# A change to a kernel

A Trainium2 kernel in Tile. Each change is traced through the code before it is run; then its result is given, and at the end why.

## The inputs

From the reference program:

~~~python
D_MODEL = 1024
BATCH = 1
SEQ = 1024
DEPTH = 2
CHUNK = 64
N_MIXERS = 2
N_MLSTM = (DEPTH + 1) // 2
N_DIFF = DEPTH // 2
M_HEADS = 4
M_DK = D_MODEL // M_HEADS
M_DV = D_MODEL // M_HEADS
M_CONV = 4
M_IN_COLS = 2 * M_HEADS * M_DK + 2 * M_HEADS * M_DV + 2 * M_HEADS
D_HEADS = 8
D_HD = D_MODEL // (2 * D_HEADS)
D_VD = 2 * D_HD
D_IN_COLS = 3 * D_HEADS * D_VD
Q_BLOCK = 128
REL_BUCKETS = 32
REL_MAX_DIST = 128
D_FF = 2816
FFN_CONV = 3
LN_EPS = 1e-5
DEEPNORM_ALPHA = (2.0 * DEPTH) ** 0.25
DEEPNORM_BETA = (8.0 * DEPTH) ** -0.25
kernel_name = "hybrid_mlstm_diffattn_convffn_trunk"
_drawn_inputs = setup_inputs
def setup_inputs(seed: int = 0) -> dict:
    key = jax.random.key(seed)
    ks = jax.random.split(key, 24)
    f32 = jnp.float32
    nrm = lambda k, shape, s: jax.random.normal(k, shape, f32) * s
    D = D_MODEL
    b_i = nrm(ks[7], (N_MLSTM, M_HEADS), 0.1)
    b_f = jnp.linspace(3.0, 6.0, M_HEADS, dtype=f32)[None, :] + nrm(ks[8], (N_MLSTM, M_HEADS), 0.1)
    return {
        "x": nrm(ks[0], (BATCH, SEQ, D), 1.0),
        "c": nrm(ks[1], (BATCH, D), 1.0),
        "w_ada": nrm(ks[2], (DEPTH, D, 6 * D), 0.1 * D ** -0.5),
        "b_ada": nrm(ks[3], (DEPTH, 6 * D), 0.02),
        "ln_g": 1.0 + nrm(ks[4], (DEPTH, 2, D), 0.02),
        "ln_b": nrm(ks[5], (DEPTH, 2, D), 0.02),
        "m_w_in": nrm(ks[6], (N_MLSTM, D, M_IN_COLS), D ** -0.5),
        "m_b_gate": jnp.concatenate([b_i, b_f], axis=-1),
        "m_conv_w": nrm(ks[9], (N_MLSTM, M_CONV, 2 * M_HEADS * M_DK), M_CONV ** -0.5),
        "m_conv_b": nrm(ks[10], (N_MLSTM, 2 * M_HEADS * M_DK), 0.02),
        "m_norm_g": 1.0 + nrm(ks[11], (N_MLSTM, M_HEADS * M_DV), 0.02),
        "m_w_out": nrm(ks[12], (N_MLSTM, M_HEADS * M_DV, D), DEEPNORM_BETA * (M_HEADS * M_DV) ** -0.5),
        "d_w_in": nrm(ks[13], (N_DIFF, D, D_IN_COLS), D ** -0.5),
        "d_lambda": nrm(ks[14], (N_DIFF, 4, D_HD), 0.1),
        "d_norm_g": 1.0 + nrm(ks[15], (N_DIFF, D_HEADS * D_VD), 0.02),
        "d_w_out": nrm(ks[16], (N_DIFF, D_HEADS * D_VD, D), DEEPNORM_BETA * (D_HEADS * D_VD) ** -0.5),
        "rel_bias": nrm(ks[17], (REL_BUCKETS, D_HEADS), 0.3),
        "f_w_up": nrm(ks[18], (DEPTH, D, 2 * D_FF), D ** -0.5),
        "f_conv_w": nrm(ks[19], (DEPTH, FFN_CONV, 2 * D_FF), FFN_CONV ** -0.5),
        "f_conv_b": nrm(ks[20], (DEPTH, 2 * D_FF), 0.02),
        "f_w_down": nrm(ks[21], (DEPTH, D_FF, D), DEEPNORM_BETA * D_FF ** -0.5),
    }
def setup_inputs(seed=0):
    import zlib
    import numpy as np
    out = dict(_drawn_inputs(seed))
    spreads = {}
    factors = {'m_conv_b': 8.0, 'm_norm_g': 8.0, 'd_norm_g': 8.0, 'f_conv_b': 5.935}
    for name, (base, spread) in spreads.items():
        noise = np.random.default_rng([zlib.crc32(name.encode()), seed]).standard_normal(out[name].shape)
        drawn = base * np.exp(spread * noise) if base else spread * noise
        out[name] = __import__('jax').numpy.asarray(drawn.astype(out[name].dtype))
    for name, factor in factors.items():
        out[name] = (out[name] * factor).astype(out[name].dtype)
    return out
~~~

## The kernel

This version passes the check below. Parts that the changes do not touch are left out, as marked.

~~~python
import math
from contextlib import ExitStack, contextmanager
import numpy as np
import concourse.bacc as bacc
import concourse.bass as bass
import concourse.tile as tile
from concourse import mybir
from concourse.bass_utils import run_bass_kernel_spmd
F32 = mybir.dt.float32
F32R = mybir.dt.float32r
AF = mybir.ActivationFunctionType
ALU = mybir.AluOpType
AX = mybir.AxisListType
PSUM = bass.MemoryType.PSUM
DRAM = bass.MemoryType.DRAM
P = 128
D = 1024
S = 1024
KT = D // P
NT = S // P
HALF = 512
MH = 4
DH = 8
HD = 64
DFF = 2816
NPAIR = DFF // P
GROUPS = (3, 3, 3, 3, 3, 3, 4)
EPS = 1e-5
ALPHA = 4.0 ** 0.25
LAMBDA_INIT = 0.8 - 0.6 * math.exp(-0.3)
NEG = -1e30
LEAD = 4
C_LNG = 0
C_LNB = 32
C_MN = 64
C_DN = 72
C_MCB = 80
C_MCW = 96
C_F = 160
C_ADA = 512
C_END = 608
K_ID = 0
K_U = 128
K_MASK = 256
K_OH = 384
K_END = 768
class Trunk:
    def __init__(self, ctx, tc, a, out, upto=99, dbg=None):
        self.ctx, self.tc, self.nc, self.a, self.out = ctx, tc, tc.nc, a, out
        self.upto, self.dbg = upto, dbg
        pool = lambda name, **kw: ctx.enter_context(tc.tile_pool(name=name, **kw))
        self.cp = pool("const", bufs=1)
        self.up = self.zp = pool("u", bufs=2 * KT + NT)
        self.rp = pool("raw", bufs=3)
        self.wa = pool("wa", bufs=8)
        self.wb = None
        self.sp = pool("small", bufs=4)
        self.dp = pool("dram", bufs=1, space=DRAM)
        self.big = pool("big", bufs=2, space=PSUM)
        self.sm = pool("sm", bufs=2, space=PSUM)
        self.units = []
        self.ready = {}
        self.tail = self.last = None
        self.emitted = 0
    def bank(self, tag="b"):
        t = self.sm.tile([P, HALF], F32, tag=tag, name="bank")
        return t
    def bigbank(self):
        t = self.big.tile([P, 2 * HALF], F32, tag="big", name="big")
        return t
    def raw(self):
        t = self.rp.tile([P, D], F32, tag="raw", name="raw")
        return t
    def col(self, w=8, bufs=4, tag=None):
        t = self.sp.tile([P, w], F32, tag=tag or f"col{w}", name="col", bufs=bufs)
        return t
    def add(self, src, fold=None):
        self.units.append((src, fold))
        return len(self.units) - 1
    def _emit_unit(self, i):
        nc = self.nc
        src, fold = self.units[i]
        raw = self.raw()
        n = src.shape[-1]
        nc.sync.dma_start(out=raw[:, :n], in_=src)
        if fold is not None:
            fold(raw)
        wp = self.wa
        if self.wb is not None and i <= self.wb_last:
            self.wb_count += 1
            if self.wb_count % 5 == 0:
                wp = self.wb
        hi = wp.tile([P, D], F32R, tag="w", name="whi")
        lo = wp.tile([P, D], F32R, tag="w", name="wlo")
        nc.scalar.copy(hi[:, :n], raw[:, :n])
        nc.vector.tensor_sub(lo[:, :n], raw[:, :n], hi[:, :n].bitcast(F32))
        self.ready[i] = (hi, lo)
    def get(self, i):
        last = min(i + LEAD, self.limit)
        while self.emitted <= last:
            self._emit_unit(self.emitted)
            self.emitted += 1
        return self.ready[i]
    def mm(self, out, lhsT, rhs, start=True, stop=True, **kw):
        self.last = self.nc.tensor.matmul(out, lhsT=lhsT, rhs=rhs, start=start, stop=stop, **kw).ins
    def tr(self, out, in_, idn=None):
        self.last = self.nc.tensor.transpose(out, in_, self.idn if idn is None else idn).ins
    @contextmanager
    def queued(self):
        if self.tail is None:
            yield
        else:
            with self.tc.issue_after(self.tail):
                yield
        self.tail = self.last
    def take(self, fill, us):
        with self.queued():
            while us > 0:
                cost = next(fill, None)
                if cost is None:
                    return
                us -= cost
    def mm3(self, out, ahi, alo, bhi, blo, first, last):
        self.mm(out, ahi, bhi, first, False)
        self.mm(out, ahi, blo, False, False)
        self.mm(out, alo, bhi, False, last)
    def proj_cols(self, out, unit, half):
        for _ in self.col_steps(out, unit, half):
            pass
    def proj_steps(self, out, units, per, width, tt):
        for k in range(KT):
            self.proj_rows(out, units, per, width, tt, range(k, k + 1))
            yield 0.65 * width / HALF
    def col_steps(self, out, unit, half):
        hi, lo = unit
        sl = slice(half * HALF, (half + 1) * HALF)
        for k in range(KT):
            c = slice(k * P, (k + 1) * P)
            self.mm3(out, hi[:, c], lo[:, c], self.uhi[k][:, sl], self.ulo[k][:, sl], k == 0, k == KT - 1)
            yield 0.65
    def proj_rows(self, out, units, per, width, tt, ks=range(KT)):
        t = slice(tt * P, (tt + 1) * P)
        for k in ks:
            hi, lo = units[k // per]
            c = slice((k % per) * width, (k % per + 1) * width)
            self.mm3(out, self.uhi[k][:, t], self.ulo[k][:, t], hi[:, c], lo[:, c], k == 0, k == KT - 1)
    def constants(self):
        nc, a, cp = self.nc, self.a, self.cp
        self.ct = cp.tile([P, K_OH], F32, name="ct")
        self.pp = cp.tile([P, C_END], F32, name="pp")
        self.cvec = cp.tile([P, KT], F32, name="cvec")
        self.csrep = self.up.tile([P, KT, 32], F32, tag="u", name="csrep")
        self.bg = cp.tile([P, 8], F32, name="bg")
        nc.scalar.dma_start(out=self.cvec, in_=a["cvec"])
        nc.scalar.dma_start(out=self.ct, in_=a["ct"][:, :K_OH])
        nc.scalar.dma_start(out=self.pp, in_=a["pp"])
        nc.scalar.dma_start(out=self.bg, in_=a["bg"].broadcast_to([P, 8]))
        self.mhalf = cp.tile([P, 8], F32, name="mhalf")
        nc.vector.memset(self.mhalf, -0.5)
        self.idn = self.ct[:, K_ID:K_ID + P]
        self.ones = cp.tile([P, P], F32, name="ones")
        nc.vector.memset(self.ones, 1.0)
        self.cs = cs = cp.tile([P, KT], F32, name="cs")
        nc.scalar.activation(cs, self.cvec, AF.Silu)
        nc.vector.tensor_copy(self.csrep, cs.unsqueeze(2).broadcast_to([P, KT, 32]))
        self.ad0 = self.up.tile([P, 2, HALF], F32, tag="u", name="ad0")[0:64]
        for ch in range(2):
            for jj in range(2):
                nc.scalar.dma_start(out=self.ad0[32 * ch:32 * ch + 32, jj, :], in_=a["bada"][0, ch, :, jj * HALF:(jj + 1) * HALF].broadcast_to([32, HALF]))
        self.adac = [cp.tile([P, 4, KT], F32, name=f"adac{l}") for l in range(2)]
        self.gb = {}
    def ada_vector(self, layer, n, pool):
        nc = self.nc
        acc = pool.tile([P, D], F32, tag="acc", name="acc", bufs=1)
        for k in range(KT):
            raw = self.raw()
            nc.sync.dma_start(out=raw, in_=self.a["ada"][layer, n, k])
            if k == 0:
                nc.vector.tensor_scalar(acc, raw, self.cs[:, 0:1], None, op0=ALU.mult)
            else:
                nc.vector.scalar_tensor_tensor(acc, raw, self.cs[:, k:k + 1], acc, op0=ALU.mult, op1=ALU.add)
        if n in (2, 5):
            row = self.raw()
            nc.sync.dma_start(out=row, in_=self.a["bada"][layer, n].broadcast_to([P, D]))
            gb = self.cp.tile([P, D], F32, tag="gb", name="gb", bufs=2)
            for half in range(2):
                sl = slice(half * HALF, (half + 1) * HALF)
                ps = self.bank()
                self.mm(ps, self.ones, acc[:, sl])
                nc.vector.scalar_tensor_tensor(gb[:, sl], ps, 1.0, row[:, sl], op0=ALU.add, op1=ALU.add)
            self.gb[(layer, n // 3)] = gb
        else:
            dst = self.adac[layer][:, {0: 0, 1: 1, 3: 2, 4: 3}[n], :]
            for half in range(2):
                ps = self.bank()
                for b in range(4):
                    k = 4 * half + b
                    self.tr(ps[:, b * P:(b + 1) * P], acc[:, k * P:(k + 1) * P])
                d = dst[:, 4 * half:4 * half + 4]
                nc.vector.tensor_reduce(d, ps.rearrange("p (b k) -> p b k", b=4), axis=AX.X, op=ALU.add)
            nc.vector.tensor_add(dst, dst, self.pp[:, C_ADA + 48 * layer + 8 * n:C_ADA + 48 * layer + 8 * n + 8])
    def ada_first(self, jj):
        nc = self.nc
        ps = self.bank()
        for k in range(KT):
            raw = self.raw()
            nc.sync.dma_start(out=raw, in_=self.a["ada0"][jj, k])
            for ch in range(2):
                nc.tensor.matmul(ps[32 * ch:32 * ch + 32, :], lhsT=self.csrep[:, k, :], rhs=raw[:, ch * HALF:(ch + 1) * HALF],
                                 start=k == 0, stop=k == KT - 1, tile_position=(0, 32 * ch))
        ad = self.ad0[:, jj, :]
# ... lines 212 to 219 left out
    def first_u(self, jj):
        if jj == 0:
            self.new_u()
            self.s0 = self.cp.tile([P, KT], F32, name="s0")
        self.ada_first(jj)
        for k in range(4 * jj, 4 * jj + 4):
            t = self.up.tile([P, S], F32, tag="u", name="xt")
            self.nc.sync.dma_start(out=t, in_=self.a["xT"][k])
            self.split_u(t, k, slice(0, S), self.s0, self.adac[0][:, 0, :], t)
    def new_u(self):
        self.uhi, self.ulo = [], []
        for k in range(KT):
            hi = self.up.tile([P, S], F32R, tag="u", name="uhi")
            lo = self.up.tile([P, S], F32R, tag="u", name="ulo")
            self.uhi.append(hi)
            self.ulo.append(lo)
    def affine(self, ln, layer, which):
        nc = self.nc
        sh, sc = self.adac[layer][:, 2 * which, :], self.adac[layer][:, 2 * which + 1, :]
        s = self.cp.tile([P, KT], F32, tag="as", name="as", bufs=2)
        nc.vector.tensor_scalar(s, sc, 1.0, None, op0=ALU.add)
        if ln is None:
            return s, sh
        g = self.pp[:, C_LNG + 8 * ln:C_LNG + 8 * ln + 8]
        b = self.pp[:, C_LNB + 8 * ln:C_LNB + 8 * ln + 8]
        t = self.cp.tile([P, KT], F32, tag="ab", name="ab", bufs=2)
        nc.vector.tensor_mul(t, s, b)
# ... lines 247 to 249 left out
    def split_u(self, src, k, cols, s, b, tmp):
        nc = self.nc
        hi, lo = self.uhi[k][:, cols], self.ulo[k][:, cols]
        nc.scalar.activation(tmp, src, AF.Identity, bias=b[:, k:k + 1], scale=s[:, k:k + 1])
        nc.scalar.copy(hi, tmp)
        nc.vector.tensor_sub(lo, tmp, hi.bitcast(F32))
    def norm_tile(self, z):
        nc = self.nc
        st = self.sp.tile([P, 2, 6], F32, tag="bst", name="st", bufs=3)
        mv = self.col(2, tag="mv")
        rs = self.col(2, tag="rs")
        for h in range(2):
            nc.vector.bn_stats(st[:, h, :], z[:, h * HALF:(h + 1) * HALF])
        nc.vector.bn_aggr(mv, st.rearrange("p a b -> p (a b)"))
        nc.vector.tensor_scalar(rs[:, 1:2], mv[:, 1:2], EPS, None, op0=ALU.add)
        nc.gpsimd.tensor_tensor(rs[:, 0:1], rs[:, 1:2], self.mhalf[:, 0:1], op=ALU.pow)
        nc.vector.scalar_tensor_tensor(rs[:, 1:2], mv[:, 0:1], -1.0, rs[:, 0:1], op0=ALU.mult, op1=ALU.mult)
        nc.scalar.activation(z, z, AF.Identity, bias=rs[:, 1:2], scale=rs[:, 0:1])
    def ln_rows(self, pool, ln):
        g = pool.tile([P, D], F32, tag="lnrow", name="lng", bufs=2)
        b = pool.tile([P, D], F32, tag="lnrow", name="lnb", bufs=2)
        self.nc.scalar.dma_start(out=g, in_=self.a["lng"][ln:ln + 1].broadcast_to([P, D]))
        self.nc.scalar.dma_start(out=b, in_=self.a["lnb"][ln:ln + 1].broadcast_to([P, D]))
        return g, b
    def norm_to_u(self, zs, ln, layer, which, pool, tag):
        nc = self.nc
        s, b = self.affine(ln, layer, which)
        self.new_u()
        for t0, n in ((0, 4), (4, 2), (6, 2)):
            for tt in range(t0, t0 + n):
                self.norm_tile(zs[tt])
            for k in range(KT):
                ps = self.bank("ab"[k % 2])
                for i in range(n):
                    self.tr(ps[:, i * P:(i + 1) * P], zs[t0 + i][:, k * P:(k + 1) * P])
                tmp = pool.tile([P, HALF], F32, tag=tag, name="utmp", bufs=4)
                self.split_u(ps[:, :n * P], k, slice(t0 * P, (t0 + n) * P), s, b, tmp[:, :n * P])
    def finish_norm(self, zs, rows, dst=None):
        nc = self.nc
        g, b = rows
        def step(tt):
            nc.vector.tensor_mul(zs[tt], zs[tt], g)
            nc.vector.tensor_add(zs[tt], zs[tt], b)
            if dst is not None:
                nc.sync.dma_start(out=dst[tt * P:(tt + 1) * P, :], in_=zs[tt])
        return [lambda tt=tt: step(tt) for tt in range(NT)]
    def mix_turn(self, tt, part, src):
        nc = self.nc
        hot = self.up.tile([P, 2 * HALF], F32R, tag="u", name="hot")
        ps = self.bank()
        for i in range(4):
            self.tr(ps[:, i * P:(i + 1) * P], src(tt, 4 * part + i))
        nc.scalar.copy(hot[:, :HALF], ps)
        nc.vector.tensor_sub(hot[:, HALF:], ps, hot[:, :HALF].bitcast(F32))
        return hot
    def mix_out(self, part, first, src, zs, load=None):
        nc = self.nc
        hot = self.mix_turn(0, part, src)
        yield 0.44
        units = [self.get(first + i) for i in range(4)]
        for tt in range(NT):
            cur = hot
            if tt < NT - 1:
                hot = self.mix_turn(tt + 1, part, src)
                yield 0.44
            if part == 0:
                z = self.zp.tile([P, D], F32, tag="u", name="z")
                zs[tt] = z
                nc.sync.dma_start(out=z, in_=load[tt * P:(tt + 1) * P, :])
            z = zs[tt]
            for half in range(2):
                po = self.bank("a")
                sl = slice(half * HALF, (half + 1) * HALF)
                for i in range(4):
                    hi, lo = units[i]
                    c = slice(i * P, (i + 1) * P)
                    self.mm3(po, cur[:, c], cur[:, HALF + i * P:HALF + (i + 1) * P], hi[:, sl], lo[:, sl], i == 0, i == 3)
                    if i < 3:
                        yield 0.65
                if part == 0:
                    nc.vector.scalar_tensor_tensor(z[:, sl], z[:, sl], ALPHA, po, op0=ALU.mult, op1=ALU.add)
                else:
                    nc.vector.tensor_add(z[:, sl], z[:, sl], po)
                yield 0.65
    def fold_out(self, layer, ncol, kt):
        def f(raw):
            self.nc.vector.scalar_tensor_tensor(raw, raw, ncol[:, kt:kt + 1], self.gb[(layer, 0)], op0=ALU.mult, op1=ALU.mult)
        return f
    def mlstm(self, layer):
        nc, a, tc = self.nc, self.a, self.tc
        with tc.tile_pool(name="m", bufs=1, reuse_waits="tile") as mp:
# ... lines 341 to 343 left out
            gt = mp.tile([P, NT, 8], F32, name="gt")
            def vo_steps(h):
                units = [self.get(self.ix["vo", h, i]) for i in range(4)]
                for tt in range(NT):
                    ps = self.bank("a")
                    yield from self.proj_steps(ps, units, 2, 512, tt)
                    if tt % 4 == 0:
                        vt = mp.tile([P, 4, 258], F32, tag="v", name="v", bufs=4)
                        nc.vector.memset(vt[:, :, 256:258], 1.0)
                        v[h, tt // 4] = vt
                    nc.vector.tensor_copy(v[h, tt // 4][:, tt % 4, :256], ps[:, :256])
                    p = h // 2
                    if h % 2 == 0 and tt % 2 == 0:
                        oh[p, tt // 2] = self.zp.tile([P, 2, HALF], F32, tag="u", name="oh")
                    nc.scalar.activation(oh[p, tt // 2][:, tt % 2, (h % 2) * 256:(h % 2) * 256 + 256], ps[:, 256:], AF.Sigmoid)
            def qk_phase(h):
                for w in range(2):
                    for j in range(2):
                        unit = self.get(self.ix["qk", h, w, j])
                        ch = w * 8 + h * 2 + j
                        ps = self.bigbank()
                        for half in range(2):
                            self.proj_cols(ps[:, half * HALF:(half + 1) * HALF], unit, half)
                        t = mp.tile([P, S], F32, tag="qk", name="qk", bufs=5)
                        wc = lambda tap: self.pp[:, C_MCW + tap * 16 + ch:C_MCW + tap * 16 + ch + 1]
                        nc.scalar.activation(t, ps, AF.Identity, bias=self.pp[:, C_MCB + ch:C_MCB + ch + 1], scale=wc(3))
                        for d in range(1, 4):
                            nc.vector.scalar_tensor_tensor(t[:, d:], ps[:, :S - d], wc(3 - d), t[:, d:], op0=ALU.mult, op1=ALU.add)
                        nc.scalar.activation(t, t, AF.Silu)
                        qk[h, w, j] = t
            def gates():
                ig, fg = gt[:, :, 0:4], gt[:, :, 4:8]
                v3 = lambda t: t.rearrange("p (c h) -> p c h", h=4)
                lf = mp.tile([P, 32], F32, name="lf")
                t1 = mp.tile([P, 32], F32, name="t1")
# ... lines 379 to 388 left out
                atok = mp.tile([P, 32], F32, name="atok")
                btok = mp.tile([P, 32], F32, name="btok")
# ... lines 391 to 394 left out
                cm = mp.tile([32, P], F32, name="cm")
# ... lines 396 to 398 left out
                rw = mp.tile([1, 64], F32, name="rw")
                nc.vector.tensor_copy(rw[:, 0:32], b2[0:1, P:P + 32])
                nc.vector.tensor_copy(rw[:, 32:64], b1[0:1, 32:64])
                mpv = mp.tile([1, 36 + 32], F32, name="mpv")
# ... lines 403 to 410 left out
                mb = mp.tile([P, 68], F32, name="mb")
                nc.vector.tensor_copy(mb, b3[:, 0:68])
                mc = mp.tile([32, 1], F32, name="mc")
# ... lines 414 to 419 left out
                e4 = mp.tile([P, 4, 32], F32, name="e4")
# ... lines 421 to 427 left out
            def decay_weights(h, atok):
                wt = mp.tile([P, NT, P], F32, tag="wt", name="wt", bufs=1)
                src = bass.AP(tensor=self.mscr.tensor, offset=self.mscr.offset + h * P, ap=[[0, P], [4 * P, NT], [1, P]])
                nc.sync.dma_start(out=wt, in_=src)
                ac = atok.rearrange("p (c h) -> p c h", h=4)[:, :, h:h + 1].broadcast_to([P, NT, P])
                nc.vector.tensor_tensor(wt, ac, wt, op=ALU.subtract)
                mk = self.ct[:, K_MASK:K_MASK + P].unsqueeze(1).broadcast_to([P, NT, P])
                nc.vector.tensor_tensor(wt, wt, mk, op=ALU.min)
                nc.scalar.activation(wt, wt, AF.Exp)
                return wt
            def scores(h, c, wt, e4):
                t = slice(c * P, (c + 1) * P)
                n = c * 4 + h
                k = [qk[h, 1, j] for j in range(2)]
                b1 = self.bank()
                for j in range(2):
                    self.mm(b1[:, 0:P], k[j][:, t], qk[h, 0, j][:, t], j == 0, j == 1)
                at = mp.tile([P, P], F32, tag="at", name="at", bufs=2)
                nc.vector.scalar_tensor_tensor(at, b1[:, 0:P], 1.0 / 16.0, wt[:, c, :], op0=ALU.mult, op1=ALU.mult)
                if c == NT - 1:
                    return at, None
                b2 = self.bank()
                for j in range(2):
                    self.tr(b2[:, j * P:(j + 1) * P], k[j][:, t])
                kw = mp.tile([P, 256], F32, tag="kw", name="kw", bufs=2)
                nc.scalar.activation(kw, b2[:, :256], AF.Identity, scale=e4[:, 2, n:n + 1])
                return at, kw
            def inner(h, c, at, kw, e4, cst):
                t = slice(c * P, (c + 1) * P)
                n = c * 4 + h
                vv = v[h, c // 4][:, c % 4, :257]
                pn = self.bigbank()
                self.mm(pn[:, :257], at, vv)
                num = mp.tile([P, 257], F32, tag="num", name="num", bufs=2)
                if c:
                    for j in range(2):
                        self.mm(pn[:, HALF:HALF + 257], qk[h, 0, j][:, t], cst[:, j, :257], j == 0, j == 1)
                    nc.scalar.activation(num, pn[:, HALF:HALF + 257], AF.Identity, scale=e4[:, 0, n:n + 1])
                    nc.vector.tensor_add(num, num, pn[:, :257])
                else:
                    nc.vector.tensor_copy(num, pn[:, :257])
                if kw is not None:
                    pc = self.bigbank()
                    for j in range(2):
                        self.mm(pc[:, j * HALF:j * HALF + 257], kw[:, j * P:(j + 1) * P], vv)
                    pcv = pc.rearrange("p (j e) -> p j e", j=2)[:, :, :257]
                    new = mp.tile([P, 2, 258], F32, tag="cst", name="cst", bufs=2)
                    if c:
                        nc.vector.scalar_tensor_tensor(new[:, :, :257], cst[:, :, :257], e4[:, 3, n:n + 1], pcv, op0=ALU.mult, op1=ALU.add)
                    else:
                        nc.vector.tensor_copy(new[:, :, :257], pcv)
                    cst = new
                w = self.col(4, tag="iw")
                junk = mp.tile([P, 256], mybir.dt.bfloat16, tag="junk", name="junk", bufs=1)
                nc.scalar.activation(junk, num[:, :256], AF.Square, accum_out=w[:, 0:1])
                nc.vector.tensor_scalar(w[:, 1:2], num[:, 256:257], -1.0, e4[:, 1, n:n + 1], op0=ALU.mult, op1=ALU.max)
                nc.vector.tensor_tensor(w[:, 1:2], w[:, 1:2], num[:, 256:257], op=ALU.max)
                nc.vector.reciprocal(w[:, 1:2], w[:, 1:2])
                nc.vector.tensor_scalar(w[:, 2:3], w[:, 1:2], w[:, 1:2], 1.0 / 256.0, op0=ALU.mult, op1=ALU.mult)
                nc.vector.tensor_scalar(w[:, 2:3], w[:, 2:3], w[:, 0:1], EPS, op0=ALU.mult, op1=ALU.add)
                nc.gpsimd.tensor_tensor(w[:, 2:3], w[:, 2:3], self.mhalf[:, 0:1], op=ALU.pow)
                nc.vector.tensor_mul(w[:, 3:4], w[:, 1:2], w[:, 2:3])
                o = oh[h // 2, c // 2][:, c % 2, (h % 2) * 256:(h % 2) * 256 + 256]
                nc.vector.scalar_tensor_tensor(o, num[:, :256], w[:, 3:4], o, op0=ALU.mult, op1=ALU.mult)
                return cst
# ... lines 493 to 495 left out
            big = [self.bigbank() for _ in range(2)]
            acc = [big[i // 2][:, i % 2 * HALF:i % 2 * HALF + 264] for i in range(4)]
            acc += [self.bank("a")[:, :264] for _ in range(2)] + [self.bank("b")[:, :264]]
            for tt in range(7):
                self.proj_rows(acc[tt], vg, 3, 264, tt, range(0, 4))
            self.first_u(1)
            for tt in range(NT):
                if tt < 7:
                    ps = acc[tt]
                    self.proj_rows(ps, vg, 3, 264, tt, range(4, 8))
                else:
# ... lines 507 to 509 left out
                if tt % 4 == 0:
                    vt = mp.tile([P, 4, 258], F32, tag="v", name="v", bufs=4)
# ... lines 512 to 515 left out
            for tt in range(NT):
                ps = self.bank("a")
                self.proj_rows(ps[:, :256], og, 4, 256, tt)
                if tt % 2 == 0:
                    oht = self.zp.tile([P, 2, HALF], F32, tag="u", name="oh0")
                    oh[0, tt // 2] = oht
                nc.scalar.activation(oh[0, tt // 2][:, tt % 2, 0:256], ps[:, :256], AF.Sigmoid)
            atok, e4 = gates()
            qk_phase(0)
            zs = [None] * NT
            src = lambda tt, kt: oh[kt // 4, tt // 2][:, tt % 2, (kt % 4) * P:(kt % 4 + 1) * P]
            ada = [(2,), (3, 4), (5,), ()]
            for h in range(MH):
                wt = decay_weights(h, atok)
                cst = None
                if h < MH - 1:
                    fill = vo_steps(h + 1)
                else:
                    fill = self.mix_out(0, self.ix["mo", 0], src, zs, a["x"])
                for n in ada[h]:
                    self.ada_vector(0, n, mp)
                for c in range(NT):
                    self.take(fill, 7.0 if c == 0 else 2.2)
                    with self.queued():
                        at, kw = scores(h, c, wt, e4)
                    self.take(fill, 2.2)
                    with self.queued():
                        cst = inner(h, c, at, kw, e4, cst)
                self.take(fill, 1e9)
                if h < MH - 1:
                    qk_phase(h + 1)
            self.take(self.mix_out(1, self.ix["mo", 4], src, zs), 1e9)
        return zs
    def ffn(self, layer, zs, fp, fillers, steps):
        nc = self.nc
        act = {}
        def up(i):
            ys = []
            for part in range(2):
                unit = self.get(self.ix["up", layer, i, part])
                ch = part * NPAIR + i
                ps = self.bigbank()
                for half in range(2):
                    self.proj_cols(ps[:, half * HALF:(half + 1) * HALF], unit, half)
                y = fp.tile([P, S], F32, tag="y", name="y", bufs=4)
                base = C_F + layer * 176
                wc = lambda tap: self.pp[:, base + tap * 44 + ch:base + tap * 44 + ch + 1]
                nc.scalar.activation(y, ps, AF.Identity, bias=self.pp[:, base + 132 + ch:base + 132 + ch + 1], scale=wc(2))
                for d in range(1, 3):
                    nc.vector.scalar_tensor_tensor(y[:, d:], ps[:, :S - d], wc(2 - d), y[:, d:], op0=ALU.mult, op1=ALU.add)
                ys.append(y)
            ya, yg = ys
            nc.scalar.activation(yg, yg, AF.Gelu)
            nc.vector.tensor_mul(ya, ya, yg)
            hi = fp.tile([P, S], F32R, tag="act", name="ahi", bufs=8)
            lo = fp.tile([P, S], F32R, tag="act", name="alo", bufs=8)
            nc.scalar.copy(hi, ya)
            nc.vector.tensor_sub(lo, ya, hi.bitcast(F32))
            act[i] = (hi, lo)
        def down(members, first):
            units = [self.get(self.ix["dn", layer, i]) for i in members]
            for tt in range(NT):
                t = slice(tt * P, (tt + 1) * P)
                for half in range(2):
                    sl = slice(half * HALF, (half + 1) * HALF)
                    ps = self.bank("ab"[half])
                    for n, i in enumerate(members):
                        hi, lo = act[i]
                        whi, wlo = units[n]
                        self.mm3(ps, hi[:, t], lo[:, t], whi[:, sl], wlo[:, sl], n == 0, n == len(members) - 1)
                    z = zs[tt][:, sl]
                    if first:
                        nc.vector.scalar_tensor_tensor(z, z, ALPHA, ps, op0=ALU.mult, op1=ALU.add)
                    else:
                        nc.vector.tensor_add(z, z, ps)
        pending, i, first = None, 0, True
        for gi, g in enumerate(GROUPS):
            members = list(range(i, i + g))
            i += g
            for n, m in enumerate(members):
                up(m)
                for _ in range(min(3, len(steps))):
                    steps.pop(0)()
                if n == 0 and pending is not None:
                    down(pending, first)
                    first = False
            pending = members
            if gi < len(fillers):
                fillers[gi]()
        down(pending, first)
    def rel_bias(self, pool):
        nc = self.nc
        oneh = self.raw()
        tb = self.raw()
        nc.scalar.dma_start(out=oneh[0:32, :384], in_=self.a["ct"][0:32, K_OH:K_END])
        nc.scalar.dma_start(out=tb[0:32, :8], in_=self.a["table"])
        for h in range(DH):
            nc.vector.tensor_copy(tb[0:32, 128:256], tb[0:32, h:h + 1].broadcast_to([32, P]))
            ps = self.bank()
            nc.tensor.matmul(ps[:, :384], lhsT=tb[0:32, 128:256], rhs=oneh[0:32, :384], start=True, stop=True)
            nc.vector.tensor_copy(tb[:, 512:896], ps[:, :384])
            nc.sync.dma_start(out=self.tscr[h], in_=tb[:, 512:896])
    def lam(self):
        nc = self.nc
        t = self.raw()
        nc.scalar.dma_start(out=t[:, :256], in_=self.a["lam"].broadcast_to([P, 256]))
        v = t[:, :256].rearrange("p (a b d) -> p a b d", a=2, b=2)
        nc.vector.tensor_tensor(t[:, 256:384].rearrange("p (a d) -> p a d", a=2), v[:, :, 0, :], v[:, :, 1, :], op=ALU.mult)
        e = self.cp.tile([P, 2], F32, name="lame")
        nc.vector.tensor_reduce(e, t[:, 256:384].rearrange("p (a d) -> p a d", a=2), axis=AX.X, op=ALU.add)
        nc.scalar.activation(e, e, AF.Exp)
        self.nlam = self.cp.tile([P, 1], F32, name="nlam")
        nc.vector.tensor_scalar(self.nlam, e[:, 1:2], -LAMBDA_INIT, e[:, 0:1], op0=ALU.add, op1=ALU.subtract)
    def attention(self, layer, load):
        nc, a, tc = self.nc, self.a, self.tc
        zs = [None] * NT
        with tc.tile_pool(name="d", bufs=1, reuse_waits="tile") as dpool:
            dn = dpool.tile([P, KT], F32, name="dn")
            nc.vector.tensor_scalar(dn, self.pp[:, C_DN:C_DN + 8], 1.0 - LAMBDA_INIT, None, op0=ALU.mult)
            self.dncol = dn
            v, oo, st = {}, {}, {}
            def v_steps(pr, tt):
                if tt % 4 == 0:
                    vt = dpool.tile([P, 4, 256], F32, tag="v", name="v", bufs=4)
                    v[pr, tt // 4] = vt
                ps = self.bank("a")
                units = [self.get(self.ix["dv", pr, i]) for i in range(2)]
                yield from self.proj_steps(ps[:, :256], units, 4, 256, tt)
                nc.scalar.copy(v[pr, tt // 4][:, tt % 4, :], ps[:, :256])
            rows = [(slice(64 * c, 64 * c + 64), slice(64 - 64 * c, 128 - 64 * c)) for c in range(2)]
            def k_steps(h, half):
                if half == 0:
                    st[h] = ({}, [dpool.tile([P, S], F32R, tag="kk", name=f"kk{c}", bufs=4) for c in range(2)])
                kk = st[h][1]
                ps = self.bank("a")
                yield from self.col_steps(ps, self.get(self.ix["dqk", h, 1]), half)
                sl = slice(half * HALF, (half + 1) * HALF)
                for c, (r, ro) in enumerate(rows):
                    nc.scalar.copy(kk[c][r, sl], ps[r, :])
                    nc.vector.tensor_sub(kk[c][ro, sl], ps[r, :], kk[c][r, sl].bitcast(F32))
            def q_steps(h, half):
                ps = self.bank("a")
                yield from self.col_steps(ps, self.get(self.ix["dqk", h, 0]), half)
                for c, (r, ro) in enumerate(rows):
                    qh = dpool.tile([P, HALF], F32R, tag="qq", name="qh", bufs=8)
                    ql = dpool.tile([P, HALF], F32R, tag="qq", name="ql", bufs=8)
                    nc.scalar.mul(qh[r, :], ps[r, :], 0.125)
                    nc.vector.scalar_tensor_tensor(ql[r, :], ps[r, :], 0.125, qh[r, :].bitcast(F32),
                                                   op0=ALU.mult, op1=ALU.subtract)
                    nc.scalar.copy(qh[ro, :], qh[r, :].bitcast(F32))
                    nc.scalar.copy(ql[ro, :], ql[r, :].bitcast(F32))
                    st[h][0][half, c] = (qh, ql)
            def bias_tile(h):
                bt = dpool.tile([P, 256], F32, tag="bias", name="bias", bufs=2)
                tens = self.tscr
                src = bass.AP(tensor=tens.tensor, offset=tens.offset + h * P * 384 + 127, ap=[[383, P], [1, 256]])
                nc.scalar.dma_start(out=bt, in_=src)
                nc.vector.memset(bt[0:64, 192:256], NEG)
                return bt
            def attend(h, i, bt, sums):
# ... lines 676 to 683 left out
                for c in range(2):
                    ps = ps_[c]
                    qh, ql = qq[i // 4, c]
                    for lo in range(0, nk, HALF):
                        w = max(256, min(HALF, nk - lo))
                        sl = slice(lo, lo + w)
                        self.mm(ps[:, sl], qh[:, t], kk[c][:, sl], True, False)
                        self.mm(ps[:, sl], ql[:, t], kk[c][:, sl], False, True)
                mx = self.col(2, tag="mx")
                if i < 4:
                    w = min(256, nk)
                    near = ps2[:, :, nk - w:nk]
                    nc.vector.tensor_tensor(near, near, bt[:, 256 - w:].unsqueeze(1).broadcast_to([P, 2, w]), op=ALU.add)
                    nc.vector.tensor_reduce(mx, ps2[:, :, :nk], axis=AX.X, op=ALU.max, negate=True)
                else:
# ... lines 699 to 704 left out
                for c in range(2):
                    p = dpool.tile([P, S], F32, tag="p", name="p", bufs=3)
# ... lines 707 to 714 left out
            def turn(i, p):
                ptb = dpool.tile([P, NT, P], F32, tag="pt", name="pt", bufs=1)
# ... lines 717 to 727 left out
            def weigh(h, i, ptb, sums):
                po = self.bank()
                for b in range(i + 1):
                    self.mm(po[:, :P], ptb[:, b, :], v[h // 2, b // 4][:, b % 4, (h % 2) * P:(h % 2 + 1) * P], b == 0, b == i)
                nc.scalar.activation(po[:, P:2 * P], po[:, :P], AF.Square, accum_out=sums[:, 2, i:i + 1])
                nc.scalar.copy(oo[h][:, i, :], po[:, :P])
            def head_norm(h, sums, i0, i1):
                sl, n = slice(i0, i1), i1 - i0
                f = self.col(8, tag="f8")
                g = self.col(8, tag="g8")
                f, g = f[:, :n], g[:, :n]
                nc.vector.reciprocal(f, sums[:, 0, sl])
                nc.vector.tensor_mul(g, f, f)
                nc.vector.tensor_mul(g, g, sums[:, 2, sl])
                nc.vector.tensor_scalar(g, g, 1.0 / 128.0, EPS, op0=ALU.mult, op1=ALU.add)
                nc.gpsimd.tensor_tensor(g, g, self.mhalf[:, :n], op=ALU.pow)
                nc.vector.tensor_mul(f, f, g)
                o = oo[h][:, sl, :]
                nc.vector.tensor_tensor(o, o, f.unsqueeze(2).broadcast_to([P, n, P]), op=ALU.mult)
            src = lambda tt, kt: oo[kt][:, tt, :]
            def first():
                for tt in range(NT):
                    yield from v_steps(0, tt)
                for f in (k_steps, q_steps):
                    for half in range(2):
                        yield from f(0, half)
            def head_fill(h):
                if h == DH - 1:
                    yield from self.mix_out(0, self.ix["do", 0], src, zs, load)
                    return
                yield from k_steps(h + 1, 0)
                yield from k_steps(h + 1, 1)
                if h // 2 + 1 < DH // 2:
                    for tt in range(4 * (h % 2), 4 * (h % 2) + 4):
                        yield from v_steps(h // 2 + 1, tt)
                yield from q_steps(h + 1, 0)
                yield from q_steps(h + 1, 1)
            def weigh_norm(h, i, sums, ptb):
                with self.queued():
                    weigh(h, i, ptb, sums)
                if h == DH - 1:
                    head_norm(h, sums, i, i + 1)
                elif i == NT - 1:
                    head_norm(h, sums, 0, NT)
# ... lines 772 to 774 left out
            def turn_late():
                nonlocal turning, weighing
                if turning is not None:
                    h, i, sums, p = turning
                    with self.queued():
                        weighing = (h, i, sums, turn(i, p))
                    turning = None
            def weigh_late():
                nonlocal weighing
                if weighing is not None:
                    weigh_norm(*weighing)
                    weighing = None
            for h in range(DH):
                oo[h] = self.zp.tile([P, NT, P], F32, tag="u", name="oo")
                bt = bias_tile(h)
                sums = dpool.tile([P, 3, NT], F32, tag="sums", name="sums", bufs=3)
# ... lines 791 to 811 left out
    def plan(self):
# ... lines 813 to 853 left out
        for i in range(KT):
            def fold(raw, i=i):
                self.nc.vector.scalar_tensor_tensor(raw, raw, self.dncol[:, i:i + 1], self.gb[(1, 0)], op0=ALU.mult, op1=ALU.mult)
            ix["do", i] = self.add(a["do"][i], fold)
        self.cut2 = len(self.units) - 1
        ffn_units(1)
    def fold_down(self, l):
        def f(raw):
            self.nc.vector.tensor_mul(raw, raw, self.gb[(l, 1)])
        return f
    def debug(self, zs, n):
        if self.dbg is not None:
            for tt in range(NT):
                self.nc.sync.dma_start(out=self.dbg[n, tt * P:(tt + 1) * P, :], in_=zs[tt])
    def run(self):
        nc, tc, a = self.nc, self.tc, self.a
        self.mscr = self.dp.tile([32, P], F32, name="mscr")
        self.tscr = self.dp.tile([DH, P, 384], F32, name="tscr")
        self.xscr = self.dp.tile([S, D], F32, name="xscr")
        self.constants()
        self.plan()
        with tc.tile_pool(name="wb0", bufs=2) as self.wb:
            self.wb_last, self.wb_count = self.cut, 0
            self.first_u(0)
            zs = self.mlstm(0)
            if self.upto == 1:
                self.debug(zs, 0)
                return
            with tc.tile_pool(name="f0", bufs=1, reuse_waits="tile") as fp:
                rows = self.ln_rows(fp, 0)
                self.norm_to_u(zs, 0, 0, 1, fp, "y")
                steps = self.finish_norm(zs, rows)
                if self.upto == 2:
                    for f in steps:
                        f()
                    self.debug(zs, 0)
                    return
                self.ffn(0, zs, fp, [lambda: self.ada_vector(1, 0, fp), lambda: self.ada_vector(1, 1, fp),
                                     lambda: (self.lam(), self.rel_bias(fp)), lambda: self.ada_vector(1, 2, fp),
                                     lambda: self.ada_vector(1, 3, fp), lambda: self.ada_vector(1, 4, fp)], steps)
                rows = self.ln_rows(fp, 1)
                self.norm_to_u(zs, 1, 1, 0, fp, "y")
                steps = self.finish_norm(zs, rows, self.xscr)
                for f in steps:
                    f()
                if self.upto == 3:
                    self.debug(zs, 0)
                    return
        self.wb = None
        zs = self.attention(1, self.xscr)
        if self.upto == 4:
            self.debug(zs, 0)
            return
        with tc.tile_pool(name="wb1", bufs=2, reuse_waits="tile") as self.wb:
            self.wb_last, self.wb_count = len(self.units), 0
            with tc.tile_pool(name="f1", bufs=1, reuse_waits="tile") as fp:
                rows = self.ln_rows(fp, 2)
                self.norm_to_u(zs, 2, 1, 1, fp, "y")
                self.ada_vector(1, 5, fp)
                self.ffn(1, zs, fp, [], self.finish_norm(zs, rows))
                rows = self.ln_rows(fp, 3)
                steps = self.finish_norm(zs, rows, self.out)
                for tt in range(NT):
                    self.norm_tile(zs[tt])
                    steps[tt]()
def lay_out(i):
    f = {k: np.asarray(v, dtype=np.float32) if np.asarray(v).dtype != np.float32 else np.asarray(v) for k, v in i.items()}
# ... lines 921 to 923 left out
    o["xT"] = x.T.reshape(KT, P, S)
    cols = lambda v: v.reshape(-1, P).T
    o["cvec"] = cols(f["c"])
    w = f["w_ada"].reshape(2, KT, P, 6, D)
    o["ada"] = w.transpose(0, 3, 1, 2, 4)
    o["ada0"] = w[0, :, :, :2].reshape(KT, P, 2, 2, HALF).transpose(3, 0, 1, 2, 4).reshape(2, KT, P, D)
    o["bada"] = f["b_ada"].reshape(2, 6, 1, D)
    o["lng"], o["lnb"] = f["ln_g"].reshape(4, D), f["ln_b"].reshape(4, D)
    o["bg"] = f["m_b_gate"].reshape(1, 8)
    pp = [cols(f["ln_g"]), cols(f["ln_b"]), cols(f["m_norm_g"]), cols(f["d_norm_g"]), cols(f["m_conv_b"])]
# ... lines 934 to 937 left out
    o["pp"] = np.concatenate(pp, axis=1)
    unit = lambda m: m.reshape(KT, P, m.shape[1]).transpose(1, 0, 2)
    mw = f["m_w_in"][0]
    vg = unit(np.concatenate([mw[:, 2048:2304], mw[:, 4096:4104]], axis=1))
# ... lines 942 to 956 left out
    o["do"] = f["d_w_out"][0].reshape(KT, P, D)
    o["lam"] = f["d_lambda"].reshape(1, 256)
    o["table"] = f["rel_bias"]
    up = f["f_w_up"].reshape(2, KT, P, 2, NPAIR, P).transpose(0, 4, 3, 2, 1, 5)
    o["up"] = up.reshape(2, NPAIR, 2, P, D)
# ... lines 962 to 978 left out
def build(arrays, upto=99, with_dbg=False):
    nc = bacc.Bacc("TRN2", target_bir_lowering=False, num_devices=1, dynamic_dma_scratch_size=1024)
    a = {k: nc.dram_tensor(f"in_{k}", v.shape, F32, kind="ExternalInput").ap() for k, v in arrays.items()}
    out = nc.dram_tensor("out_0", (S, D), F32, kind="ExternalOutput").ap()
    dbg = nc.dram_tensor("dbg", (1, S, D), F32, kind="ExternalOutput").ap() if with_dbg else None
    with tile.TileContext(nc) as tc, ExitStack() as ctx:
        Trunk(ctx, tc, a, out, upto, dbg).run()
    return nc
def kernel(**inputs):
    arrays = lay_out(inputs)
    nc = build(arrays)
    r = run_bass_kernel_spmd(nc, [{f"in_{k}": v for k, v in arrays.items()}], core_ids=[0])
    return r.results[0]["out_0"].reshape(1, S, D)
~~~

## The check

Each version is built for the chip and then run in the instruction-level simulator with its race detector on. The run must end, and the outputs must be finite and agree with the reference within bounds. A version can fail by a data race, a semaphore race, a deadlock, NaN or inf, wrong values, a read of memory that it has not written, or a refusal by the build. The simulator fills memory that was never written with NaN and refuses most reads of bytes that still belong to an earlier tile. Tile gives a tile its slot at its first write; tiles of one tag take their slots in the order in which the code first writes them, while other ready work may be reordered; a deadlock over slots is found when the kernel is built.

## Change 1, to the kernel above

~~~diff
--- before.py
+++ after.py
@@ -24,7 +24,7 @@
 HD = 64
 DFF = 2816
 NPAIR = DFF // P
-GROUPS = (3, 3, 3, 3, 3, 3, 4)
+GROUPS = (4, 4, 3, 3, 3, 5)
 EPS = 1e-5
 ALPHA = 4.0 ** 0.25
 LAMBDA_INIT = 0.8 - 0.6 * math.exp(-0.3)
@@ -60,7 +60,7 @@
         self.sm = pool("sm", bufs=2, space=PSUM)
         self.units = []
         self.ready = {}
-        self.tail = self.last = None
+        self.tail = self.last = self.ada_late = None
         self.emitted = 0
     def bank(self, tag="b"):
         t = self.sm.tile([P, HALF], F32, tag=tag, name="bank")
@@ -179,6 +179,12 @@
                 nc.vector.tensor_scalar(acc, raw, self.cs[:, 0:1], None, op0=ALU.mult)
             else:
                 nc.vector.scalar_tensor_tensor(acc, raw, self.cs[:, k:k + 1], acc, op0=ALU.mult, op1=ALU.add)
+        self.ada_late = (layer, n, acc)
+    def finish_ada(self):
+        if self.ada_late is None:
+            return
+        nc = self.nc
+        (layer, n, acc), self.ada_late = self.ada_late, None
         if n in (2, 5):
             row = self.raw()
             nc.sync.dma_start(out=row, in_=self.a["bada"][layer, n].broadcast_to([P, D]))
@@ -265,9 +271,9 @@
         nc.gpsimd.tensor_tensor(rs[:, 0:1], rs[:, 1:2], self.mhalf[:, 0:1], op=ALU.pow)
         nc.vector.scalar_tensor_tensor(rs[:, 1:2], mv[:, 0:1], -1.0, rs[:, 0:1], op0=ALU.mult, op1=ALU.mult)
         nc.scalar.activation(z, z, AF.Identity, bias=rs[:, 1:2], scale=rs[:, 0:1])
-    def ln_rows(self, pool, ln):
-        g = pool.tile([P, D], F32, tag="lnrow", name="lng", bufs=2)
-        b = pool.tile([P, D], F32, tag="lnrow", name="lnb", bufs=2)
+    def ln_rows(self, pool, ln, tag, bufs):
+        g = pool.tile([P, D], F32, tag=tag, name="lng", bufs=bufs)
+        b = pool.tile([P, D], F32, tag=tag, name="lnb", bufs=bufs)
         self.nc.scalar.dma_start(out=g, in_=self.a["lng"][ln:ln + 1].broadcast_to([P, D]))
         self.nc.scalar.dma_start(out=b, in_=self.a["lnb"][ln:ln + 1].broadcast_to([P, D]))
         return g, b
@@ -524,7 +530,7 @@
             qk_phase(0)
             zs = [None] * NT
             src = lambda tt, kt: oh[kt // 4, tt // 2][:, tt % 2, (kt % 4) * P:(kt % 4 + 1) * P]
-            ada = [(2,), (3, 4), (5,), ()]
+            ada = {(0, 0): 2, (0, 4): 3, (1, 0): 4, (1, 4): 5}
             for h in range(MH):
                 wt = decay_weights(h, atok)
                 cst = None
@@ -532,15 +538,17 @@
                     fill = vo_steps(h + 1)
                 else:
                     fill = self.mix_out(0, self.ix["mo", 0], src, zs, a["x"])
-                for n in ada[h]:
-                    self.ada_vector(0, n, mp)
                 for c in range(NT):
+                    if (h, c) in ada:
+                        self.ada_vector(0, ada[h, c], mp)
                     self.take(fill, 7.0 if c == 0 else 2.2)
                     with self.queued():
                         at, kw = scores(h, c, wt, e4)
                     self.take(fill, 2.2)
                     with self.queued():
                         cst = inner(h, c, at, kw, e4, cst)
+                        if c % 4 == 3:
+                            self.finish_ada()
                 self.take(fill, 1e9)
                 if h < MH - 1:
                     qk_phase(h + 1)
@@ -567,8 +575,8 @@
             ya, yg = ys
             nc.scalar.activation(yg, yg, AF.Gelu)
             nc.vector.tensor_mul(ya, ya, yg)
-            hi = fp.tile([P, S], F32R, tag="act", name="ahi", bufs=8)
-            lo = fp.tile([P, S], F32R, tag="act", name="alo", bufs=8)
+            hi = fp.tile([P, S], F32R, tag="act", name="ahi", bufs=10)
+            lo = fp.tile([P, S], F32R, tag="act", name="alo", bufs=10)
             nc.scalar.copy(hi, ya)
             nc.vector.tensor_sub(lo, ya, hi.bitcast(F32))
             act[i] = (hi, lo)
@@ -600,10 +608,11 @@
                     down(pending, first)
                     first = False
             pending = members
+            self.finish_ada()
             if gi < len(fillers):
                 fillers[gi]()
         down(pending, first)
-    def rel_bias(self, pool):
+    def rel_bias(self):
         nc = self.nc
         oneh = self.raw()
         tb = self.raw()
@@ -615,6 +624,9 @@
             nc.tensor.matmul(ps[:, :384], lhsT=tb[0:32, 128:256], rhs=oneh[0:32, :384], start=True, stop=True)
             nc.vector.tensor_copy(tb[:, 512:896], ps[:, :384])
             nc.sync.dma_start(out=self.tscr[h], in_=tb[:, 512:896])
+    def small_tables(self):
+        self.lam()
+        self.rel_bias()
     def lam(self):
         nc = self.nc
         t = self.raw()
@@ -626,13 +638,14 @@
         nc.scalar.activation(e, e, AF.Exp)
         self.nlam = self.cp.tile([P, 1], F32, name="nlam")
         nc.vector.tensor_scalar(self.nlam, e[:, 1:2], -LAMBDA_INIT, e[:, 0:1], op0=ALU.add, op1=ALU.subtract)
-    def attention(self, layer, load):
+    def attention(self, layer, load, xs):
         nc, a, tc = self.nc, self.a, self.tc
         zs = [None] * NT
         with tc.tile_pool(name="d", bufs=1, reuse_waits="tile") as dpool:
             dn = dpool.tile([P, KT], F32, name="dn")
             nc.vector.tensor_scalar(dn, self.pp[:, C_DN:C_DN + 8], 1.0 - LAMBDA_INIT, None, op0=ALU.mult)
             self.dncol = dn
+            spill = self.finish_norm(xs, self.ln_rows(dpool, 1, "p", 3), self.xscr)
             v, oo, st = {}, {}, {}
             def v_steps(pr, tt):
                 if tt % 4 == 0:
@@ -748,6 +761,7 @@
             def first():
                 for tt in range(NT):
                     yield from v_steps(0, tt)
+                    spill[tt]()
                 for f in (k_steps, q_steps):
                     for half in range(2):
                         yield from f(0, half)
@@ -880,7 +894,7 @@
                 self.debug(zs, 0)
                 return
             with tc.tile_pool(name="f0", bufs=1, reuse_waits="tile") as fp:
-                rows = self.ln_rows(fp, 0)
+                rows = self.ln_rows(fp, 0, "act", 10)
                 self.norm_to_u(zs, 0, 0, 1, fp, "y")
                 steps = self.finish_norm(zs, rows)
                 if self.upto == 2:
@@ -888,30 +902,27 @@
                         f()
                     self.debug(zs, 0)
                     return
-                self.ffn(0, zs, fp, [lambda: self.ada_vector(1, 0, fp), lambda: self.ada_vector(1, 1, fp),
-                                     lambda: (self.lam(), self.rel_bias(fp)), lambda: self.ada_vector(1, 2, fp),
-                                     lambda: self.ada_vector(1, 3, fp), lambda: self.ada_vector(1, 4, fp)], steps)
-                rows = self.ln_rows(fp, 1)
+                self.ffn(0, zs, fp, [(lambda n=n: self.ada_vector(1, n, fp)) for n in (0, 1, 2, 3, 4)] + [self.small_tables], steps)
                 self.norm_to_u(zs, 1, 1, 0, fp, "y")
-                steps = self.finish_norm(zs, rows, self.xscr)
-                for f in steps:
-                    f()
                 if self.upto == 3:
+                    for f in self.finish_norm(zs, self.ln_rows(fp, 1, "act", 10)):
+                        f()
                     self.debug(zs, 0)
                     return
         self.wb = None
-        zs = self.attention(1, self.xscr)
+        zs = self.attention(1, self.xscr, zs)
         if self.upto == 4:
             self.debug(zs, 0)
             return
         with tc.tile_pool(name="wb1", bufs=2, reuse_waits="tile") as self.wb:
             self.wb_last, self.wb_count = len(self.units), 0
             with tc.tile_pool(name="f1", bufs=1, reuse_waits="tile") as fp:
-                rows = self.ln_rows(fp, 2)
+                rows = self.ln_rows(fp, 2, "act", 10)
                 self.norm_to_u(zs, 2, 1, 1, fp, "y")
                 self.ada_vector(1, 5, fp)
+                self.finish_ada()
                 self.ffn(1, zs, fp, [], self.finish_norm(zs, rows))
-                rows = self.ln_rows(fp, 3)
+                rows = self.ln_rows(fp, 3, "y", 4)
                 steps = self.finish_norm(zs, rows, self.out)
                 for tt in range(NT):
                     self.norm_tile(zs[tt])
~~~

### Trace

1. Hunks in order.
- `GROUPS` becomes (4,4,3,3,3,5).
- `ada_late` is added to the state.
- `ada_vector` is split. The DVE accumulation stays; `finish_ada` now holds the `raw()` row, the two "b" banks and the matmuls or transposes.
- `ln_rows` takes a tag and a bufs count ("act" 10, "p" 3, "y" 4); tag "lnrow" goes.
- `mlstm`: the `ada` dict places vectors 2,3,4,5 at (h,c) = (0,0),(0,4),(1,0),(1,4); `finish_ada` runs inside `queued()` at c = 3 and 7.
- `ffn`: "act" bufs go 8 to 10; `finish_ada` runs before each filler.
- `rel_bias` loses its argument; `small_tables` is new.
- `attention` receives `xs` and does the layer-norm spill to `xscr` in `first()`.
- `run` is adjusted to match.

2. Groups. The sum is 4+4+3+3+3+5 = 22 = NPAIR. "act" at two tiles per member: group 0 holds the 2 rows plus 8 = 10. Steps are popped 3, 3, 2 over `up(0)` to `up(2)`, so the rows are released before `up(4)`. Group 1's first member makes 8+2 = 10, then `down` frees 8. Group 5's first member makes 6+2 = 8, `down` frees 6, then four more make 2+8 = 10. It fits.

3. Space. "act" grows by 2 tiles of 4096 bytes; "lnrow" loses 2 of the same. The net in the f pools is 0. In the "d" pool, "p" already has 3 slots of 4096 bytes.

4. Weights for a group of five. `wa` has 8 tiles, four units; `wb` has 2 tiles, one unit, taken by every fifth unit. Five consecutive units therefore fit exactly. Whether the last five dn units are consecutive rests on `ffn_units`, partly left out. Look-ahead beyond five waits for the matmuls, and nothing in `down` needs a later tile, so this closes on the printed lines.

5. `ada_vector(0, 2)` at h=0, c=0. It runs before the first `take`, so its eight raws precede any raw that `vo_steps(1)` emits. `acc` (bufs=1) is complete on DVE without waiting for the fill.

6. Fill units at h=0. The first `next(fill)` runs `units = [self.get(self.ix["vo", h, i]) for i in range(4)]`. `get` emits up to `i + LEAD`, so after the fourth call four further units are emitted; by use these are qk of head 1 (the order is in `plan`, partly left out). The units' window is eight: vo1 0 to 3 and next 0 to 3. Slots hold five, whatever the phase of `wb_count % 5`, since a `wb` unit at position 5, 6 or 7 has its predecessor at 0, 1 or 2, a vo unit. So positions 5, 6, 7 cannot write `hi`: `nc.scalar.copy(hi[:, :n], raw[:, :n])` waits for a slot. Their raws have been loaded and stay held: three raws, and `self.rp` has bufs=3.

7. When are the vo units released? `proj_rows` reads `units[k // per]` with per=2 for every tt, so even unit 0 is read at tt=7. The fill has 64 steps of 0.65. A take of 7.0 runs 11 steps (10 steps leave 0.5) and one of 2.2 runs 4. At the inner of c=3 the count is 11+4+3·8 = 39, so tt=4 is in progress. The 64th step comes in the first take of c=7.

8. `finish_ada` at c=3 with n=2: does it need anything stuck? It executes `row = self.raw()` and then the DMA into `row`. Tiles of tag "raw" are first written in code order, so `row` follows the three stuck raws and needs a slot that one of them must give up. None does until vo1's matmuls end (step 7). So `row` is not written while steps 40 to 64 are outstanding.

9. Does that hold up PE? Both halves take `ps = self.bank()`, tag "b", bufs=2. The matmuls `self.mm(ps, self.ones, acc[:, sl])` can run, but the evacuation `nc.vector.scalar_tensor_tensor(gb[:, sl], ps, 1.0, row[:, sl], ...)` reads `row`. Both "b" banks stay held.
At c=4, `scores` executes `b1 = self.bank()`, a third "b" tile, and its first matmul has no slot.

10. Could the remaining vo matmuls overtake `scores`? They write tag "a", so no data stops them. But `take` runs under `queued()`, which opens `self.tc.issue_after(self.tail)`, with `tail` the last PE instruction of the preceding block. The first take at c=4 follows the `finish_ada` matmuls and gives 4 steps, 43 in total. The second follows `scores`, whose last instruction is a transpose into `b2`, also tag "b". Every later fill matmul has an edge to that chain, so steps 44 to 64 cannot issue.
The cycle: vo matmuls wait for `scores`; `scores` waits for a "b" bank; the bank waits for the evacuation; that waits for `row`; `row` waits for a raw slot; the raw waits for the copy into a weight slot; the slot waits for the vo matmuls. The old code issued the row before the fill began, so it stood ahead of the look-ahead raws.

11. The other deferred vectors. n=3 at (0,4): its raws also queue behind the stuck ones, but its finish at c=7 comes after step 64, so it would resolve. n=4 at (1,0) has its raws before that head's fill and needs no row. n=5 at (1,4) reads a row, but at c=7, after the fill has ended. Only n=2 is caught.

12. FFN finishes. There, no `queued()` edge orders the ups behind `finish_ada`, and the look-ahead raws wait only on matmuls emitted earlier or free to proceed. `acc` with bufs=1 is finished before the next filler writes it. n=4 is finished at gi=5, before `norm_to_u`. Vector 5 of layer 1 is finished explicitly. This closes.

13. Spill in attention. `finish_norm(xs, ...)` runs each step in `first()`, tt = 0 to 7, after `norm_to_u` has read `zs`; `mix_out` loads `xscr` at the last head. Rows in "p" use 2 of 3 slots and are last read at `spill[7]`. The DRAM tile's write and read are tracked, as the context traces them. The loop that takes `first()` is left out.

14. Legality. The new instructions are the old ones moved; matmul outputs stay at 512 fp32 columns, the one-bank limit that the Trainium skill's PSUM page gives. DVE takes one PSUM input in the gb evacuation. No operand is refused.

15. Weighing. The one fault is the cycle in steps 6 to 10. It rests on exact counts: eight units against five slots, three raws against three, two "b" banks against two. The unseen elements are the order in `plan` and the value of `limit`; any order that follows use gives the same count. It is met when slots are scheduled, before any value is computed. The forecast is a deadlock over slots at the build.

Verdict before the run: it deadlocks (chance of passing: 8 in 100).

### Result

The version deadlocked.

~~~text
DeadlockException: Deadlock detected!
Tile wt_1843 (needed by I-1844, InstDMACopy from kernel.py::437) is waiting for a slot of tag 'wt' (without tag= or offset=, a tile's tag is its name) of pool 'm' (bufs=1); all of that tag's slots are held by wt_1027.
Tile whi_1065 (needed by I-1067, InstTensorCopy from kernel.py::95) is waiting for a slot of tag 'w' of pool 'wb0' (bufs=2); all of that tag's slots are held by whi_785, wlo_786.
Tile whi_1071 (needed by I-1073, InstTensorCopy from kernel.py::95) is waiting for a slot of tag 'w' of pool 'wa' (bufs=8); all of that tag's slots are held by whi_1059, whi_846, whi_907, whi_968, wlo_1060, wlo_847, wlo_908, wlo_969.
Tile raw_1342 (needed by I-1343, InstDMACopy from kernel.py::190) is waiting for a slot of tag 'raw' (without tag= or offset=, a tile's tag is its name) of pool 'raw' (bufs=3); all of that tag's slots are held by raw_1063, raw_1069, raw_1075.
Tile v_2201 (needed by I-2202, InstMemset from kernel.py::358) is waiting for a slot of tag 'v' (without tag= or offset=, a tile's tag is its name) of pool 'm' (bufs=4); all of that tag's slots are held by v_1106, v_1379, v_1922, v_428.
Tile bank_1393 (needed by I-1394, InstMatmult from kernel.py::105) is waiting for a slot of tag 'b' of pool 'sm' (bufs=2); all of that tag's slots are held by bank_1345, bank_1348.
If the tiles on a line above must be live at the same time, raise bufs= for their tag or give some of them another tag.
  line 1000, in kernel: nc = build(arrays)
  line 995, in build: with tile.TileContext(nc) as tc, ExitStack() as ctx:
~~~

## Trying a fix

Steps 6 to 10 found this. raw_1063, raw_1069 and raw_1075 are the stuck look-ahead raws. bank_1345 and bank_1348 await `row`, so bank_1393 has no slot. `row` must load before the fill without keeping a raw slot; its destination `gb` can hold it.

~~~diff
--- before.py
+++ after.py
@@ -180,19 +180,20 @@
             else:
                 nc.vector.scalar_tensor_tensor(acc, raw, self.cs[:, k:k + 1], acc, op0=ALU.mult, op1=ALU.add)
-        self.ada_late = (layer, n, acc)
+        gb = None
+        if n in (2, 5):
+            gb = self.cp.tile([P, D], F32, tag="gb", name="gb", bufs=2)
+            nc.sync.dma_start(out=gb, in_=self.a["bada"][layer, n].broadcast_to([P, D]))
+        self.ada_late = (layer, n, acc, gb)
     def finish_ada(self):
         if self.ada_late is None:
             return
         nc = self.nc
-        (layer, n, acc), self.ada_late = self.ada_late, None
+        (layer, n, acc, gb), self.ada_late = self.ada_late, None
         if n in (2, 5):
-            row = self.raw()
-            nc.sync.dma_start(out=row, in_=self.a["bada"][layer, n].broadcast_to([P, D]))
-            gb = self.cp.tile([P, D], F32, tag="gb", name="gb", bufs=2)
             for half in range(2):
                 sl = slice(half * HALF, (half + 1) * HALF)
                 ps = self.bank()
                 self.mm(ps, self.ones, acc[:, sl])
-                nc.vector.scalar_tensor_tensor(gb[:, sl], ps, 1.0, row[:, sl], op0=ALU.add, op1=ALU.add)
+                nc.vector.scalar_tensor_tensor(gb[:, sl], ps, 1.0, gb[:, sl], op0=ALU.add, op1=ALU.add)
             self.gb[(layer, n // 3)] = gb
         else:
~~~

`finish_ada` no longer takes a raw tile, so both banks can be evacuated while the look-ahead raws stay stuck. Tag "gb" keeps two slots and adds no space. Layer 0 fills them; each layer 1 vector reuses one whose folds are past. The add in place reads and writes equal elements, and `self.gb` is still set only at the finish. The larger groups and the spill in attention were never reached by the failed build and carry the remaining risk. Chance of passing: 86 in 100.

The patched version passed the check.

The pass confirms that the cycle is gone. The patch cures the fault: the bias takes no raw slot, and deferral, groups and spill stay. "must load before the fill without keeping a raw slot" is too strong, since by the printed lines either half breaks this cycle. The finish could load `gb` itself, as its tag is not "raw". A `row` loaded before the fill could also keep its raw slot, as the evacuation would then wait for no look-ahead raw. The price is a "gb" slot held from `ada_vector` on. The patched version was not run on a chip.

## Why change 1 failed

The deciding rule comes from the code and the stated slot order: tiles of one tag are first written in code order, so a tile asked for late comes after the look-ahead tiles and gets no slot while they hold all of them. Before the change, `ada_vector` wrote `row` before the first `take`, ahead of those raws. With the bias in `gb`, the evacuation has no place in that order.

On a chip. The build stops while the instructions are being ordered, so no program exists and nothing reaches a chip.

The trace in hindsight. Right cause. Steps 6 to 10 decided it, and the message bears out eight units against five slots, three held raws, the row DMA and two held "b" banks.

Step 8 is false in "None does until vo1's matmuls end". Vo unit 0 serves k=0 and 1, so its last read is step 58. `whi_785`, likely that unit, sits in `wb0`, where `whi_1065` waits, so one raw could go then. The cycle stands, since steps 44 to 58 are blocked too.

Step 6 guessed the look-ahead units from the left-out `plan`; the result confirms the count. Steps 4 and 13 touch left-out lines; the patched version contains those parts unchanged and passes the check.

To carry over. When work that takes a tile from a shared tag is moved to after a look-ahead loader has run, count the loader's tiles that still hold or wait for slots ahead of it in that tag, and check whether their release depends on instructions queued behind the moved work.
